# A change to a kernel

A Trainium2 kernel in Tile. Each change is traced through the code before it is run; then its result is given, and at the end why.

## The inputs

From the reference program:

~~~python
D_MODEL = 1024
BATCH = 1
SEQ = 256
DEPTH = 2
CTX_LEN = 256
GRID_W = 64
M_WIDTH = D_MODEL // 2
M_HEAD_DIM = 128
M_HEADS = M_WIDTH // M_HEAD_DIM
N_WIDTH = D_MODEL - M_WIDTH
N_HEAD_DIM = 64
N_HEADS = N_WIDTH // N_HEAD_DIM
MIX_WIDTH = M_WIDTH + N_WIDTH
G_COLS = 4 * M_HEADS
Q_COLS = 2 * M_WIDTH + N_WIDTH
KV_COLS = 2 * M_WIDTH + G_COLS + 2 * N_WIDTH
N_IN = Q_COLS + KV_COLS
CONV_WIDTH = 3
CHUNK = 128
WIN_H = 8
WIN_W = 16
ROPE_AXIS_DIM = M_HEAD_DIM // 2
ROPE_BASE = 10000.0
N_EXPERTS = 16
N_GROUPS = 4
EXPERTS_PER_GROUP = N_EXPERTS // N_GROUPS
TOP_K = 2
MOE_D_FF = 512
NORM_EPS = 1e-6
F_BIAS_LO = 3.0
F_BIAS_HI = 6.0
kernel_name = "hybrid_mlstm_natten_grouped_moe_dit"
_drawn_inputs = setup_inputs
def setup_inputs(seed: int = 0) -> dict:
    key = jax.random.key(seed)
    ks = jax.random.split(key, 24)
    f32 = jnp.float32
    def nrm(k, shape, s):
        return jax.random.normal(k, shape, f32) * s
    gate_base = jnp.concatenate([jnp.zeros((M_HEADS,), f32), jnp.linspace(F_BIAS_LO, F_BIAS_HI, M_HEADS),
                                 jnp.zeros((M_HEADS,), f32), jnp.linspace(F_BIAS_LO, F_BIAS_HI, M_HEADS)])
    return {
        "x": nrm(ks[0], (BATCH, SEQ, D_MODEL), 1.0),
        "c": nrm(ks[1], (BATCH, D_MODEL), 1.0),
        "ctx": nrm(ks[2], (BATCH, CTX_LEN, D_MODEL), 1.0),
        "c_ctx": nrm(ks[3], (D_MODEL,), 1.0),
        "ada_w": nrm(ks[4], (DEPTH, D_MODEL, 6 * D_MODEL), 0.5 * D_MODEL ** -0.5),
        "ada_b": nrm(ks[5], (DEPTH, 6 * D_MODEL), 0.02),
        "norm1_w": 1.0 + nrm(ks[6], (DEPTH, D_MODEL), 0.02),
        "w_in": nrm(ks[7], (DEPTH, D_MODEL, N_IN), D_MODEL ** -0.5),
        "conv_w": nrm(ks[8], (DEPTH, CONV_WIDTH, 2 * M_WIDTH), CONV_WIDTH ** -0.5),
        "conv_b": nrm(ks[9], (DEPTH, 2 * M_WIDTH), 0.02),
        "gate_b": gate_base[None, :] + nrm(ks[10], (DEPTH, G_COLS), 0.1),
        "mnorm_w": 1.0 + nrm(ks[11], (DEPTH, M_WIDTH), 0.02),
        "rpb": nrm(ks[12], (DEPTH, N_HEADS, 2 * WIN_H - 1, 2 * WIN_W - 1), 0.1),
        "w_out": nrm(ks[13], (DEPTH, MIX_WIDTH, D_MODEL), MIX_WIDTH ** -0.5),
        "norm2_w": 1.0 + nrm(ks[14], (DEPTH, D_MODEL), 0.02),
        "router_w": nrm(ks[15], (D_MODEL, N_EXPERTS), D_MODEL ** -0.5),
        "router_b": nrm(ks[16], (N_EXPERTS,), 0.01),
        "exp_w1": nrm(ks[17], (DEPTH, N_EXPERTS, D_MODEL, MOE_D_FF), D_MODEL ** -0.5),
        "exp_w3": nrm(ks[18], (DEPTH, N_EXPERTS, D_MODEL, MOE_D_FF), D_MODEL ** -0.5),
        "exp_w2": nrm(ks[19], (DEPTH, N_EXPERTS, MOE_D_FF, D_MODEL), MOE_D_FF ** -0.5),
        "final_norm_w": 1.0 + nrm(ks[20], (D_MODEL,), 0.02),
    }
def setup_inputs(seed=0):
    import zlib
    import numpy as np
    out = dict(_drawn_inputs(seed))
    spreads = {}
    factors = {'norm1_w': 8.0, 'conv_b': 44.52, 'mnorm_w': 5.593, 'rpb': 8.0, 'final_norm_w': 8.817}
    for name, (base, spread) in spreads.items():
        noise = np.random.default_rng([zlib.crc32(name.encode()), seed]).standard_normal(out[name].shape)
        drawn = base * np.exp(spread * noise) if base else spread * noise
        out[name] = jnp.asarray(drawn.astype(out[name].dtype))
    for name, factor in factors.items():
        out[name] = (out[name] * factor).astype(out[name].dtype)
    return out
~~~

## The kernel

This version passes the check below. Parts that the changes do not touch are left out, as marked.

~~~python
import itertools
from contextlib import ExitStack
import numpy as np
import concourse.bass as bass
import concourse.tile as tile
from concourse import mybir
from concourse.bass import ds
F32 = mybir.dt.float32
F32R = mybir.dt.float32r
BF = mybir.dt.bfloat16
I32 = mybir.dt.int32
AF = mybir.ActivationFunctionType
# ... lines 13 to 16 left out
P = 128
D = 1024
KT = D // P
# ... lines 20 to 24 left out
NE = 16
# ... lines 26 to 29 left out
T2, T4 = 8, 3
# ... lines 31 to 54 left out
def alternate(a, b):
    gens = [a, b]
    while gens:
        g = gens.pop(0)
        if next(g, None):
            gens.append(g)
# ... lines 61 to 64 left out
class Stream:
# ... lines 66 to 68 left out
    def preload(self, n):
        while n and self.units:
            self.raws.append(self.K.load(self.units.pop(0)))
            n -= 1
    def next(self, ahead=None):
        ahead = self.ahead if ahead is None else ahead
        while len(self.parts) < 1 + ahead and (self.raws or self.units):
            if not self.raws:
                self.preload(1)
            self.parts.append(self.K.split(self.raws[0], 2 * self.q))
# ... lines 79 to 82 left out
class Kernel:
# ... lines 84 to 120 left out
        slots = self.work.tile([P, 512], F32, name="slots_f", tag="t2", bufs=T2)[:, :P]
        nc.gpsimd.iota(slots, pattern=[[1, P]], base=0, channel_multiplier=0,
                       allow_small_or_imprecise_dtypes=True)
        self.slots = p.tile([P, P], F32, name="slots")
# ... lines 125 to 142 left out
    def load_x(self, g):
        self.nc.sync.dma_start(self.X[:, g], self.a["x" if g > 1 else "ctx"][g % 2 * P:(g % 2 + 1) * P])
# ... lines 145 to 147 left out
        t = pool.tile([P, 4, 512], F32, name="raw").rearrange("p a b -> p (a b)")
        (queue or self.nc.sync).dma_start(t, src)
        return t.rearrange("p (k n) -> p k n", n=n)
    def split(self, raw, k, n=2):
        pool = self.hilos[self.nhilo % len(self.hilos)]
        self.nhilo += 1
        hi = pool.tile([P, 2, 512], F32R, name="whi")
        lo = pool.tile([P, 2, 512], F32R, name="wlo")
        self.nc.scalar.copy(hi[:, :n], raw[:, k:k + n])
        self.nc.vector.tensor_tensor(lo[:, :n], raw[:, k:k + n], hi[:, :n].bitcast(F32), op=ALU.subtract)
        return hi, lo
    def ps(self, dt=F32):
        return self.psum.tile([P, 512], dt, name="ps")
# ... lines 161 to 165 left out
    def ada_bias(self, l, c, n, step):
# ... lines 167 to 169 left out
        self.nc.sync.dma_start(b[0:2 * n], bass.AP(tensor=src.tensor, offset=src.offset + l * 6 * D + c * 512,
# ... lines 171 to 179 left out
    def ada_norm1(self, l, out, raws):
# ... lines 181 to 187 left out
        A = self.pers.tile([P, KT, 2], F32, name=f"n1A{l}")
        out[l] = (A, S)
        for half in range(2):
# ... lines 191 to 212 left out
    def ada_rows(self, l):
# ... lines 214 to 222 left out
        ps = acc
        nc.tensor.matmul(ps[:32], self.selrow, part, start=True, stop=True)
        nc.scalar.copy(self.mods[:32], ps[:32])
# ... lines 226 to 228 left out
        ps = self.ps()
# ... lines 230 to 232 left out
    def rstd(self, src, n, width, name):
        nc = self.nc
        ss = self.work.tile([P, 16], F32, name="ss" + name)
        junk = self.work.tile([P, 1024], F32, name="junk", tag="t4", bufs=T4)
# ... lines 237 to 242 left out
    def rstd_row(self, g):
        nc = self.nc
        ss = self.work.tile([P, 4], F32, name="n2q", bufs=4)
        junk = self.work.tile([P, 1024], F32, name="junk", tag="t4", bufs=T4)
        for half in range(2):
            s = slice(half * 512, (half + 1) * 512)
            self.squared = nc.scalar.activation(junk[:, s], self.X[:, g, s], AF.Square, accum_out=ss[:, half:half + 1])
        nc.vector.tensor_scalar(ss[:, 2:3], ss[:, 0:1], 1.0 / D, EPS, op0=ALU.mult, op1=ALU.add)
        self.summed = nc.vector.scalar_tensor_tensor(ss[:, 2:3], ss[:, 1:2], 1.0 / D, ss[:, 2:3], op0=ALU.mult,
# ... lines 252 to 254 left out
    def norm1_T(self, r_, use, rows=None):
# ... lines 256 to 258 left out
        for i in range(2):
            r = rows[i] if rows else self.rstd_row(g0 + i)
            xs.append([self.work.tile([P, 512], F32, name="xs", tag="t2", bufs=T2) for _ in range(2)])
            nc.vector.tensor_scalar(xs[i][0], self.X[:, g0 + i, :512], r, None, op0=ALU.mult)
            nc.scalar.mul(xs[i][1], self.X[:, g0 + i, 512:], r)
# ... lines 264 to 271 left out
    def norm1_mod(self, l, k, r_, src):
        nc = self.nc
        A, S = self.ada_out[l]
# ... lines 275 to 319 left out
    def proj_gates(self, l, out):
        nc = self.nc
        v8 = lambda t: t.rearrange("p a b -> p (a b)")[:, :KT * P].rearrange("p (k m) -> p k m", k=KT)
        w = v8(self.raw.tile([P, 4, 512], F32, name="raw"))
        nc.sync.dma_start(w, self.a["w_gates"][l])
        yield True
        hi = v8(self.hilo.tile([P, 2, 512], F32R, name="whi"))
        lo = v8(self.hilo.tile([P, 2, 512], F32R, name="wlo"))
        nc.scalar.copy(hi, w)
        nc.vector.tensor_tensor(lo, w, hi.bitcast(F32), op=ALU.subtract)
        ps = self.ps()
        out.append(ps)
# ... lines 332 to 337 left out
    def conv(self, l, accs, dst, ctx, k_side):
        nc, w = self.nc, self.work
        g0 = 0 if ctx else 1
        Y = []
        for i, ps in enumerate(accs):
# ... lines 343 to 350 left out
            Y.append(y)
        yield True
        for i, y in enumerate(Y):
# ... lines 354 to 369 left out
    def gates(self, l, got):
        nc, w, m = self.nc, self.work, self.mix
        ps = got[0]
        gb = w.tile([64, 2], F32, name="gb")
        nc.gpsimd.dma_start(gb, self.a["gate_cols"][l])
        I = w.tile([P, 512], F32, name="gI", tag="t2", bufs=T2)[:64]
# ... lines 376 to 380 left out
        nc.scalar.copy(I[0:4], ps[0:4])
        nc.scalar.copy(v2(I[32:36]), v(ps[32:36]))
        nc.scalar.copy(Fr[0:4], ps[64:68])
        nc.scalar.copy(v2(Fr[32:36]), v(ps[96:100]))
        R = 36
        I, Fr = I[:R], Fr[:R]
# ... lines 387 to 420 left out
        nc.scalar.copy(WI[:R], wf)
        nc.vector.tensor_tensor(WI[64:64 + R], wf, WI[:R].bitcast(F32), op=ALU.subtract)
        yield True
        at = w.tile([P, 512], F32, name="gat", tag="t2", bufs=T2)[:64]
        nc.gpsimd.memset(at, 0.0)
        nc.scalar.copy(at[0:4], a[0:4])
        nc.scalar.copy(v2(at[32:36]), v(a[32:36]))
# ... lines 428 to 432 left out
        yield "rows"
# ... lines 434 to 451 left out
    def mlstm_head(self, h, lat_only):
# ... lines 453 to 455 left out
        tiles = (2, 3) if lat_only else (0, 1, 2, 3)
# ... lines 457 to 459 left out
        for d in range(2):
# ... lines 461 to 469 left out
            DT.append(dt)
# ... lines 471 to 473 left out
            WT.append(wt)
# ... lines 475 to 479 left out
            WB.append(wb)
# ... lines 481 to 490 left out
        for d in range(2):
            kw = w.tile([P, 4, P], F32, name="kw", tag="t2", bufs=T2)
            nc.vector.tensor_tensor(kw, pk.rearrange("p (g t) -> p g t", g=4), bcast(WT[d], [P, 4, P]), op=ALU.mult)
            KW.append(kw)
# ... lines 495 to 497 left out
        for d in range(2):
# ... lines 499 to 509 left out
            CS.append(C)
# ... lines 511 to 539 left out
    def attention(self, l, tiles, done):
# ... lines 541 to 543 left out
        def scores(g, i):
            lat = g >= 2
            n, s = 512 if lat else 256, slice(g * P, (g + 1) * P)
            if i == 0:
                st[g] = [w.tile([P, 8], F32, name="asum"), None]
            if lat and i % 2 == 0:
                self.B = w.tile([P, 64, 4, 4], F32, name="rpbt", tag="t4", bufs=T4)
# ... lines 551 to 562 left out
            for j in range(2):
                h, S = 2 * i + j, psS[j]
                if lat:
# ... lines 566 to 571 left out
                nc.vector.tensor_reduce(mx, S[:, :n], axis=AX.X, op=ALU.max, negate=True)
                p = w.tile([P, 512], F32, name="pr", tag="t2", bufs=T2)
                nc.scalar.activation(p[:, :n], S[:, :n], AF.Exp, bias=mx, accum_out=st[g][0][:, h:h + 1])
                out.append(p)
            return out
        def turn(g, i, ps):
# ... lines 578 to 580 left out
            for j, p in enumerate(ps):
# ... lines 582 to 585 left out
                (nc.vector.tensor_copy if j and i % 2 else nc.scalar.copy)(t[:, :n], pT[:, :n])
                out.append(t)
# ... lines 588 to 608 left out
        ps, ts = {}, {}
# ... lines 610 to 617 left out
    def transposed(self, src, dst_hi, dst_lo, s, full=None):
        nc = self.nc
        n = src.shape[1] // P
        for kg in range(0, n, 4):
# ... lines 622 to 626 left out
            nc.scalar.copy(dst_hi[:, kg:kg + m, s], p3)
            nc.vector.tensor_tensor(dst_lo[:, kg:kg + m, s], p3, dst_hi[:, kg:kg + m, s].bitcast(F32),
                                    op=ALU.subtract)
    def mixer(self, l):
        nc, tc, a = self.nc, self.tc, self.a
        last = l == DEPTH - 1
        tiles = (2, 3) if last else (0, 1, 2, 3)
        tok = slice(256, 512) if last else slice(0, 512)
        mp = lambda n, side=None: tc.tile_pool(name=f"{n}{l}", bufs=1, side=side, reuse_waits="tile")
        with mp("mixA") as m:
# ... lines 637 to 658 left out
            with mp("mixN") as mn:
# ... lines 660 to 675 left out
                fill = chain(self.proj_T(st, tok, ev_nq), self.proj_T(st, slice(0, 512), ev_nk),
                             self.proj_tok(st, range(4), lambda g, ps: nc.scalar.copy(self.nv[:, g], ps)))
# ... lines 678 to 696 left out
                def mo():
# ... lines 698 to 704 left out
                    mt.extend((m.tile([P, KT, 512], F32R, name="hh"), m.tile([P, KT, 512], F32R, name="hl")))
# ... lines 706 to 708 left out
                def natt_done(g, pO, pR):
                    s = slice(g * P, (g + 1) * P)
                    r = self.work.tile([P, 512], F32, name="nrs", tag="t2", bufs=T2)
                    nc.scalar.copy(r, pR)
# ... lines 713 to 715 left out
                    nc.scalar.copy(mt[0][:, 4:8, s], t3)
# ... lines 717 to 731 left out
    def mixer_front(self, l, got, pg, st, tok):
# ... lines 733 to 745 left out
        def conv(acc, dst, ctx, k_side):
            convs.append(self.conv(l, acc, dst, ctx, k_side))
# ... lines 748 to 750 left out
        v = self.proj_tok(st, range(4), lambda g, ps: nc.scalar.copy(
            self.vt[:, g, :, 0:128], ps.rearrange("p (h e) -> p h e", h=4)))
        if l == 0:
            def xT(k, r_):
                return (self.qT, self.kT)[k // 4][:, k % 4:k % 4 + 2, slice(0, 256) if r_ else slice(256, 512)]
            def keep(r_):
                return lambda k, p3: (nc.scalar.copy if k % 4 else nc.vector.tensor_copy)(xT(k, r_), p3)
# ... lines 758 to 805 left out
        rows = False
        for _ in q:
            rows = rows or next(gates) == "rows"
        for i, _ in enumerate(k):
            if i == 0:
                next(convs[0])
            for _ in range(l + 1):
                rows = rows or next(gates) == "rows"
        while not rows:
            rows = next(gates) == "rows"
# ... lines 816 to 828 left out
    def out_proj(self, l, tiles, mh, ml, pool):
# ... lines 830 to 839 left out
        def add(half, g, acc):
            t = self.work.tile([P, 512], F32, name="ypr", tag="t2", bufs=T2)
            nc.vector.tensor_tensor(t, acc, mb[int(g < 2)], op=ALU.mult)
            x = self.X[:, g, half * 512:(half + 1) * 512]
            nc.vector.tensor_tensor(x, x, t, op=ALU.add)
        def square(half, g):
            junk = self.work.tile([P, 512], F32, name="junk2", tag="t2", bufs=T2)
            nc.scalar.activation(junk, self.X[:, g, half * 512:(half + 1) * 512], AF.Square,
# ... lines 848 to 851 left out
        def mod2(half):
            for r in kinds:
                mb[r] = pool.tile([P, 512], F32, name=f"mb{r}")
                nc.scalar.copy(mb[r], self.mod_bcast(self.mods, 2, half, r))
# ... lines 856 to 902 left out
    def open_right(self, name, l, bufs):
        p = self.tc.tile_pool(name=f"{name}{l}", bufs=bufs, side="right", reuse_waits="tile")
        self.right.append(p)
# ... lines 906 to 909 left out
    def zero_rows(self):
        nc = self.nc
        self.yd = self.dram.tile([2 * T, D], F32, name="yd")
# ... lines 913 to 916 left out
    def norm2_cols(self, l, tiles):
# ... lines 918 to 923 left out
        self.A2 = {r: self.X[:, 0] if l else m.tile([P, D], F32, name=f"A2{r}") for r in kinds}
        self.S2 = {r: self.X[:, 1] if l else m.tile([P, D], F32, name=f"S2{r}") for r in kinds}
        if l:
            self.h2h = m.tile([P, nt, D], F32R, name="h2h")
            self.h2l = m.tile([P, nt, D], F32R, name="h2l")
        else:
            self.hd = self.dram.tile([nt * P, D], F32, name="hd")
# ... lines 931 to 934 left out
        for r in kinds:
            nc.gpsimd.dma_start(self.A2[r], self.row_bcast("norm2_w", l * D, D))
# ... lines 937 to 941 left out
        A = m.tile([P, KT, 2], F32, name="A2c")
        S = m.tile([P, KT, 2], F32, name="S2c")
        for half in range(2):
# ... lines 945 to 964 left out
    def norm2_mods(self, r):
        nc = self.nc
        for half in range(2):
# ... lines 968 to 970 left out
            nc.scalar.copy(self.S2[r][:, s], self.mod_bcast(self.mods, 3, half, r))
    def norm2_turn(self, g, kg):
        nc = self.nc
        pt = self.ps()
        for j in range(4):
            k = kg * 4 + j
            nc.tensor.transpose(pt[:, j * P:(j + 1) * P], self.X[:, g, k * P:(k + 1) * P], self.ident)
        hT = self.work.tile([P, 4, P], F32, name="h2T", tag="t2", bufs=T2)
        self.turned = (nc.scalar.copy if kg else nc.vector.tensor_copy)(hT, pt.rearrange("p (k t) -> p k t", k=4))
        self.h2T[g, kg] = hT
    def norm2_logits(self, l, g, kg):
# ... lines 982 to 992 left out
        nc.vector.tensor_scalar(q[:, 0:1], self.ss2[:, 0, g:g + 1], 1.0 / D, EPS, op0=ALU.mult, op1=ALU.add)
        nc.vector.scalar_tensor_tensor(q[:, 1:2], self.ss2[:, 1, g:g + 1], 1.0 / D, q[:, 0:1], op0=ALU.mult, op1=ALU.add)
# ... lines 995 to 1001 left out
    def norm2_rows(self, l, g):
        nc, w = self.nc, self.work
        r, i = int(g < 2), g - 2 if l else g
        h2 = w.tile([P, D], F32, name="h2", tag="t4", bufs=T4)
        for half in range(2):
            s = slice(half * 512, (half + 1) * 512)
            spare = g == 3 and half == 1 or g == 2 and l == 0
            if spare:
                nc.scalar.mul(h2[:, s], self.X[:, g, s], self.r2[:, g:g + 1])
                nc.gpsimd.tensor_tensor(h2[:, s], h2[:, s], self.A2[r][:, s], op=ALU.mult)
            else:
                nc.vector.scalar_tensor_tensor(h2[:, s], self.X[:, g, s], self.r2[:, g:g + 1], self.A2[r][:, s],
# ... lines 1014 to 1016 left out
        if l:
            nc.scalar.copy(self.h2h[:, i], h2)
# ... lines 1019 to 1036 left out
    def load_rows(self, u):
# ... lines 1038 to 1042 left out
        rows = []
        for i, n in enumerate(("whi", "wlo")):
            t = pool.tile([P, 2, 512], F32, name=n)
            self.nc.sync.dma_start(t.rearrange("p k n -> p (k n)"), u[:, i * 1024:(i + 1) * 1024])
            rows += [t[:, 0], t[:, 1]]
        return rows
    def prefetch(self, n, queue=None):
        while len(self.loaded) < n:
# ... lines 1051 to 1053 left out
            self.loaded.append(self.load_rows(u) if self.whole else self.load(u, queue))
# ... lines 1055 to 1058 left out
    def moe(self, l):
        nc, tc, a = self.nc, self.tc, self.a
        tiles = (2, 3) if l else (0, 1, 2, 3)
        nt = len(tiles)
        with tc.tile_pool(name=f"moe{l}", bufs=1, reuse_waits="tile") as m, \
                tc.tile_pool(name=f"moe2{l}", bufs=2, reuse_waits="tile") as m2, \
# ... lines 1065 to 1081 left out
            self.mb5, self.side = {}, []
            def mod5():
                for r in ((0,) if l else (1, 0)):
                    self.mb5[r] = self.X[:, 0] if l else self.moeA.tile([P, D], F32, name="S20" if r else "S21")
                    for half in range(2):
                        nc.scalar.copy(self.mb5[r][:, half * 512:(half + 1) * 512],
# ... lines 1088 to 1110 left out
    def route_tile(self, l, i):
# ... lines 1112 to 1117 left out
        V.tensor_reduce(mx, lg, axis=AX.X, op=ALU.max, negate=True)
# ... lines 1119 to 1126 left out
        V.tensor_reduce(gs, pr, axis=AX.X, op=ALU.max)
        V.tensor_reduce(gm, gs, axis=AX.X, op=ALU.max)
        V.scalar_tensor_tensor(key[:, 0:4], gs, gm, self.rank16[:, 0:4], op0=ALU.is_equal, op1=ALU.mult)
        V.tensor_reduce(k1, key[:, 0:4], axis=AX.X, op=ALU.max)
# ... lines 1131 to 1133 left out
        for j in range(2):
            c = t("col2", [2])
            V.tensor_reduce(c[:, 0:1], sel, axis=AX.X, op=ALU.max)
            V.scalar_tensor_tensor(key, sel, c[:, 0:1], self.rank16, op0=ALU.is_equal, op1=ALU.mult)
            V.tensor_reduce(c[:, 1:2], key, axis=AX.X, op=ALU.max)
# ... lines 1139 to 1143 left out
        if not l:
            nc.scalar.mul(R["val"][:, i, :, 0], O, self.tokp[:, i:i + 1])
            nc.scalar.copy(R["val"][:, i, 1, 1], O[:, 1])
        G = nc.gpsimd
# ... lines 1148 to 1153 left out
    def route_slots(self, l, i):
# ... lines 1155 to 1158 left out
        else:
            both = self.moeA.tile([P, 2, NE], F32, name="rt_both", bufs=2)
            V.tensor_tensor(both, R["O"][:, i], bcast(self.earlier(i)[:, None, :], [P, 2, NE]), op=ALU.mult)
            V.tensor_reduce(R["slot"][:, i], both, axis=AX.X, op=ALU.add)
# ... lines 1163 to 1199 left out
    def count(self):
# ... lines 1201 to 1206 left out
        V.tensor_reduce(cm, pp, axis=AX.X, op=ALU.max)
# ... lines 1208 to 1216 left out
    def expert_in(self, x, acc):
        nc = self.nc
        acc.extend((self.ps(), self.ps()))
# ... lines 1220 to 1243 left out
    def expert_out(self, aT, py, start, stop):
        nc = self.nc
        ah, al = aT
        w2 = self.take(2)
        for half in range(2):
            for k2 in range(2):
                hi, lo = self.split(w2[half], k2 * 2)
                for kk in range(2):
                    k = k2 * 2 + kk
                    nc.tensor.matmul(py[half], ah[:, k], hi[:, kk], start=start and k == 0, stop=False)
                    nc.tensor.matmul(py[half], al[:, k], hi[:, kk], start=False, stop=False)
                    nc.tensor.matmul(py[half], ah[:, k], lo[:, kk], start=False, stop=stop and k == 3)
                self.aside()
    def aside(self):
        if self.side and next(self.side[0], None) is None:
            self.side.pop(0)
    def pipeline(self, x_of, gate_of, done, per, between=None):
        gens, accs = {}, {}
        def begin(e):
            accs[e] = []
            gens[e] = self.expert_in(x_of(e), accs[e])
            next(gens[e])
        begin(0)
        run(gens[0])
        for e in range(NE):
            if e + 1 < NE:
                begin(e + 1)
            aT = self.expert_act(accs[e], gate_of(e), 1 if e + 1 < NE else 2)
            if between and e + 1 == NE:
                between()
            if e % per == 0:
                py = [self.ps(), self.ps()]
            self.expert_out(aT, py, e % per == 0, e % per == per - 1)
            if e + 1 < NE:
                run(gens[e + 1])
            if e % per == per - 1:
                done(e, py)
    def experts(self, l, nt, R, hd, yd, mod5):
        nc, tc, m, m2 = self.nc, self.tc, self.m, self.m2
        ntok = nt * P
        idx, d = self.dispatch()
        XG = [self.moeA.tile([P, D], F32, name=n) for n in ("A20", "S20", "A21")]
        for x in XG:
            nc.gpsimd.memset(x, 0.0)
        scats = []
        gat = lambda e: self.gather(hd, idx[:, 0, e:e + 1], ntok, XG[e % 3]) if e < NE else None
        gat(0)
        gat(1)
        held = self.routed, self.turned
        self.count()
        with tc.issue_after(self.routed_mm.ins), tc.issue_after(self.routed.ins):
            run(self.fill)
        self.overflow(l, nt, R, hd, yd)
        oht = R["oh"].bitcast(F32)
        Y, kept, lat, halves = {}, [], {}, [slice(0, 512), slice(512, 1024)]
        def x_of(e):
            gat(e + 2)
            x = []
            for half in halves:
                x.append([m2.tile([P, 4, P], F32R, name=n, bufs=3) for n in ("xh", "xl")])
                self.transposed(XG[e % 3][:, half], *x[-1], slice(0, P))
            return x
        def done(e, py):
            if e == NE - 1:
                return combine(py)
            if e == NE - 2:
                return first(py)
            y = self.work.tile([P, D], F32, name="y", tag="t4", bufs=T4)
            for half in range(2):
                nc.scalar.copy(y[:, half * 512:(half + 1) * 512], py[half])
            sc = self.scatter(yd, idx[:, 1, e:e + 1], ntok, y)
            for o in scats:
                self.tc.declare_no_dep(sc.ins, o.ins, reason="other rows")
            scats.append(sc)
            if e == NE - 3:
                self.prefetch(6)
                with tc.issue_after(sc.ins):
                    self.prefetch(8, nc.gpsimd)
                mod5()
                for j in range(2):
                    for i in range(nt):
# ... lines 1325 to 1360 stand in the diff
            self.lat_rows = [self.rstd_row(g) for g in (2, 3)]
            self.lat_done = self.squared, self.summed, self.powed
# ... lines 1363 to 1375 stand in the diff
        nc, tc, m, m2 = self.nc, self.tc, self.m, self.m2
        V, X = nc.vector, self.X
        halves = [slice(0, 512), slice(512, 1024)]
        G, W, A, Y = {}, {}, {}, {}
        slots1 = m.tile([P, 2, B], F32, name="slots1")
        V.tensor_scalar(slots1, self.slots.rearrange("p (b s) -> p b s", b=2), 1.0, None, op0=ALU.add)
        def gather(ps, n, k, oh, b, es):
            i = 0
            for src in (self.h2h, self.h2l):
                for j in range(nt):
                    nc.tensor.matmul(ps[:, n], src[:, j, k * P:(k + 1) * P],
                                     oh[:, j, b, es].rearrange("p e s -> p (e s)"), start=i == 0,
                                     stop=i == 2 * nt - 1, skip_group_check=True)
                    i += 1
        def group(g):
            oh = m2.tile([P, nt, 2, 4, B], F32R, name="goh")
            og = m2.tile([P, nt, 4, B], F32, name="gog")
            for i in range(nt):
                for e in range(4):
                    self.routed = V.tensor_scalar(oh[:, i, :, e], slots1, R["sg"][:, i, 4 * g + e:4 * g + e + 1], None,
                                                  op0=ALU.is_equal)
            yield True
            xT = m2.tile([P, KT, 4, B], F32, name="xT")
            for k in range(0, KT, 2):
                ps = self.ps()
                for kk in range(2):
                    gather(ps, slice(kk * 256, kk * 256 + 256), k + kk, oh, 0, slice(0, 4))
                (nc.scalar.copy if k % 4 else V.tensor_copy)(xT[:, k:k + 2],
                                                             ps.rearrange("p (k e s) -> p k e s", k=2, e=4))
                yield True
            for i in range(nt):
                nc.gpsimd.tensor_tensor(og[:, i], oh[:, i, 1].bitcast(F32),
                                        bcast(R["gate"][:, i, 4 * g:4 * g + 4, None], [P, 4, B]), op=ALU.mult)
            two = lambda i, pr: oh[:, i, 0, 2 * pr:2 * pr + 2].rearrange("p e s -> p (e s)").bitcast(F32)
            ps = self.ps()
            for pr in range(2):
                for i in range(nt):
                    nc.tensor.matmul(ps[:, 4 * pr:4 * pr + 4], two(i, pr), R["gate"][:, i, 4 * g:4 * g + 4],
                                     start=i == 0, stop=i == nt - 1, skip_group_check=True)
            gate = m2.tile([P, 2, 4], F32, name="ggate")
            V.tensor_copy(gate, ps[:, 0:8].rearrange("p (r e) -> p r e", r=2))
            ps = self.ps()
            oht = m2.tile([P, 2, nt, P], F32R, name="goht")
            for pr in range(2):
                for i in range(nt):
                    j = pr * nt + i
                    nc.tensor.transpose(ps[:, j * P:(j + 1) * P], two(i, pr), self.ident)
            nc.scalar.copy(oht, ps.rearrange("p (r i t) -> p r i t", r=2, i=nt))
            G[g] = oh, og, xT, oht, gate
            yield True
        def pair(o, k, x, wa, wb, n):
            for c, wt in ((0, wa), (B, wb)):
                nc.tensor.matmul(o[c:c + B], x, wt, start=k == 0, stop=k == n - 1, tile_position=(0, c),
                                 skip_group_check=True)
        def inner(x, w, ks, ps, odd=0):
            for k in ks:
                pair(ps, k, x(k), w[2 * (k // 4) + 1 - odd][k % 4], w[2 * (k // 4) + odd][k % 4], KT)
        def act(ps, odd=0, gate=None):
            a, b = slice(odd * B, odd * B + B), slice(B - odd * B, 2 * B - odd * B)
            s = self.work.tile([P, 512], F32, name="s1", tag="t2", bufs=T2)
            nc.scalar.activation(s[a], ps[b], AF.Silu)
            if gate is None:
                V.tensor_tensor(s[a], ps[a], s[a], op=ALU.mult)
            else:
                V.scalar_tensor_tensor(s[a], ps[a], gate[a], s[a], op0=ALU.mult, op1=ALU.mult)
            return s[a], self.ident[a, a]
        def turn(s, ident):
            pt = self.ps()
            for j in range(4):
                nc.tensor.transpose(pt[:, j * B:(j + 1) * B], s[:, j * P:(j + 1) * P], ident)
            aT = m2.tile([P, 4, B], F32, name="aT")
            nc.scalar.copy(aT, pt[:, :4 * B].rearrange("p (k s) -> p k s", k=4))
            return aT
        def outer(aT, w):
            py = self.ps()
            for k in range(4):
                pair(py, k, aT[:, k], w[4][k], w[5][k], 4)
            return py
        def rows(y, py):
            for c, s in zip((0, B), halves):
                V.tensor_tensor(y[:, s], py[c:c + B], self.mb5[0][c:c + B, s], op=ALU.mult)
        def extra(e):
# ... lines 1458 to 1463 left out
            nc.scalar.copy(x, ps.rearrange("p (k s) -> p k s", k=KT))
# ... lines 1465 to 1471 left out
            nc.scalar.copy(oht, ps[:B, :nt * P])
            y = self.work.tile([P, D], F32, name="y", tag="t4", bufs=T4)[:B]
            rows(y, outer(aT, W[e]))
            for i in range(nt):
                for h, s in enumerate(halves):
                    nc.tensor.matmul(acc[i][h], oht[:, i * P:(i + 1) * P], y[:, s], start=False, stop=False,
                                     skip_group_check=True)
        def combine(n, last=False):
            oht = G[n // 2][3][:, n % 2]
            for i in range(nt):
                for h, s in enumerate(halves):
                    if last:
                        nc.tensor.matmul(acc[i][h], oht[:, i].bitcast(F32), Y[n][:, s], start=False, stop=True,
                                         skip_group_check=True)
                    else:
                        for part in Y[n]:
                            nc.tensor.matmul(acc[i][h], oht[:, i], part[:, s], start=False, stop=False,
                                             skip_group_check=True)
        def parts(n):
            t = Y[n]
            yh = self.work.tile([P, D], F32R, name="gyh", tag="t4", bufs=T4)
            yl = self.work.tile([P, D], F32R, name="gyl", tag="t4", bufs=T4)
            nc.scalar.copy(yh, t)
            V.tensor_tensor(yl, t, yh.bitcast(F32), op=ALU.subtract)
            Y[n] = yh, yl
        def final(i, x):
            ss = self.work.tile([P, 4], F32, name="n2q", bufs=4)
            o = [self.work.tile([P, 512], F32, name="fin", tag="t2", bufs=T2) for _ in range(2)]
            for h, s in enumerate(halves):
                junk = self.work.tile([P, 512], F32, name="junk2", tag="t2", bufs=T2)
                nc.scalar.activation(junk, x[h], AF.Square, accum_out=ss[:, h:h + 1])
                V.tensor_tensor(o[h], x[h], X[:, 1, s], op=ALU.mult)
            V.tensor_scalar(ss[:, 2:3], ss[:, 0:1], 1.0 / D, EPS, op0=ALU.mult, op1=ALU.add)
            V.scalar_tensor_tensor(ss[:, 2:3], ss[:, 1:2], 1.0 / D, ss[:, 2:3], op0=ALU.mult, op1=ALU.add)
# ... lines 1506 to 1508 left out
            for h, s in enumerate(halves):
# ... lines 1510 to 1515 left out
        acc = [[self.ps() for _ in halves] for _ in range(nt)]
        for i in range(nt):
            for h, s in enumerate(halves):
                nc.tensor.matmul(acc[i][h], self.ident, X[:, 2 + i, s], start=True, stop=False, skip_group_check=True)
# ... lines 1520 to 1523 left out
        nc.gpsimd.dma_start(X[:, 1], self.row_bcast("final_norm_w", 0, D))
# ... lines 1525 to 1527 left out
        for e in range(NE):
# ... lines 1529 to 1535 left out
            if e % 4 == 0 and e + 4 < NE:
                self.side.append(group(e // 4 + 1))
# ... lines 1538 to 1545 left out
            if not odd:
                Y[n] = self.work.tile([P, D], F32, name="yp", tag="t4", bufs=T4)
            py = outer(aT, W.pop(e))
            rows(Y[n][odd * B:odd * B + B], py)
# ... lines 1550 to 1559 left out
        for i in range(nt):
            for h, s in enumerate(halves):
                (V.tensor_copy if h else nc.scalar.copy)(X[:, 2 + i, s], acc[i][h])
        v = nc.values_load(R["cnt"][0:1, 0:1], min_val=0, max_val=nt * P)
        with tc.If(v > P):
            self.overflow_rows(l, nt, R)
            for i in range(nt):
                final(i, [X[:, 2 + i, s] for s in halves])
    def add_mod5(self, y, g, half):
# ... lines 1569 to 1571 left out
        nc.vector.tensor_tensor(t, y, self.mb5[int(g < 2)][:, s], op=ALU.mult)
        nc.vector.tensor_tensor(self.X[:, g, s], self.X[:, g, s], t, op=ALU.add)
    def overflow_expert(self, l, e, src, idx, ntok, gate):
        nc, m, m2, a = self.nc, self.m, self.m2, self.a
        xg = self.work.tile([P, D], F32, name="oxg", tag="t4", bufs=T4)
        nc.gpsimd.memset(xg, 0.0)
        self.gather(src, idx, ntok, xg)
        xT = self.work.tile([P, KT, P], F32, name="oxT", tag="t4", bufs=T4)
# ... lines 1580 to 1587 left out
        for n in range(2):
# ... lines 1589 to 1593 left out
            hps.append(ps)
# ... lines 1595 to 1602 left out
        y = self.work.tile([P, D], F32, name="oy", tag="t4", bufs=T4)
        for half in range(2):
# ... lines 1605 to 1609 left out
            nc.scalar.copy(y[:, half * 512:(half + 1) * 512], ps)
# ... lines 1611 to 1620 left out
                f = m.tile([P, NE, 3], F32, name="of")
# ... lines 1622 to 1632 left out
    def overflow_rows(self, l, nt, R):
        nc, tc, m, m2 = self.nc, self.tc, self.m, self.m2
        V, ntok = nc.vector, nt * P
        hd = self.dram.tile([ntok, D], F32, name="ghd")
        yd = self.dram.tile([2 * ntok, D], F32, name="gyd")
        z = self.work.tile([P, D], F32, name="oz", tag="t4", bufs=T4)
# ... lines 1639 to 1641 left out
        slot = m.tile([P, nt, 2], F32, name="g_slot")
        val = m.tile([P, nt, 2, 3, NE], F32, name="g_val")
        for i in range(nt):
            h2 = self.work.tile([P, D], F32, name="oh2", tag="t4", bufs=T4)
            V.tensor_tensor(h2, self.h2h[:, i].bitcast(F32), self.h2l[:, i].bitcast(F32), op=ALU.add)
            nc.sync.dma_start(hd[i * P:(i + 1) * P], h2)
            for c in range(2):
                O = R["O"][:, i, c]
                V.tensor_tensor(val[:, i, c, 0], O, R["sg"][:, i], op=ALU.mult)
                V.tensor_reduce(slot[:, i, c:c + 1], val[:, i, c, 0], axis=AX.X, op=ALU.add)
# ... lines 1652 to 1686 left out
    def build(self):
        nc, tc, a = self.nc, self.tc, self.a
        with tc.tile_pool(name="pers", bufs=1) as self.pers, \
                tc.tile_pool(name="raw", bufs=RAW) as self.raw, \
                tc.tile_pool(name="hilo", bufs=2) as self.hilo, \
                tc.tile_pool(name="work", bufs=2) as self.work, \
                tc.tile_pool(name="psum", bufs=8, space=PSUM) as self.psum, \
# ... lines 1694 to 1697 left out
            self.X = self.pers.tile([P, 4, D], F32, name="X")
# ... lines 1699 to 1702 left out
            for l in range(DEPTH):
                self.mixer(l)
                self.dump(f"xm{l}", self.X)
                self.moe(l)
                self.dump(f"xo{l}", self.X)
# ... lines 1708 to 1738 left out
def _layout(inputs):
# ... lines 1740 to 1745 left out
    o["ada_w"] = units(g["ada_w"]).transpose(0, 4, 1, 3, 2, 5).reshape(2, 12, 2, P, 2048).copy()
# ... lines 1747 to 1790 left out
~~~

## The check

Each version is built for the chip and then run in the instruction-level simulator with its race detector on. The run must end, and the outputs must be finite and agree with the reference within bounds. A version can fail by a data race, a semaphore race, a deadlock, NaN or inf, wrong values, a read of memory that it has not written, or a refusal by the build. The simulator fills memory that was never written with NaN and refuses most reads of bytes that still belong to an earlier tile. Tile gives a tile its slot at its first write; tiles of one tag take their slots in the order in which the code first writes them, while other ready work may be reordered; a deadlock over slots is found when the kernel is built.

## Change 1, to the kernel above

~~~diff
--- before.py
+++ after.py
@@ -1325,36 +1325,31 @@
                         nc.vector.tensor_scalar(R["oh"][:, i, j], self.slots, float(1 + i * P),
                                                 d[:, 0, NE - 2 + j:NE - 1 + j], op0=ALU.add, op1=ALU.is_equal)
         def first(py):
-            kept.append(modulated(py, XG[(NE + 1) % 3], XG[NE % 3]))
-            for g in (2, 3):
+            kept.extend(modulated(py, XG[(NE + 1 - r) % 3], r) for r in range(2))
+            for g in (2, 3, 0, 1):
                 read(g)
                 for s in halves:
                     y = Y[g][:, 0, s]
                     nc.gpsimd.tensor_tensor(y, y, Y[g][:, 1, s], op=ALU.add)
-                    nc.vector.tensor_tensor(y, y, self.mb5[0][:, s], op=ALU.mult)
+                    nc.vector.tensor_tensor(y, y, self.mb5[int(g < 2)][:, s], op=ALU.mult)
                     nc.vector.tensor_tensor(self.X[:, g, s], self.X[:, g, s], y, op=ALU.add)
-            for g in (0, 1):
-                read(g)
-                for s in halves:
-                    y = Y[g][:, 0, s]
-                    nc.gpsimd.tensor_tensor(y, y, Y[g][:, 1, s], op=ALU.add)
-        def modulated(py, t, y):
+        def modulated(py, t, r):
             for half, s in enumerate(halves):
-                nc.vector.tensor_tensor(t[:, s], py[half], self.mb5[0][:, s], op=ALU.mult)
-                nc.scalar.copy(y[:, s], py[half])
-            return t, y
+                nc.vector.tensor_tensor(t[:, s], py[half], self.mb5[r][:, s], op=ALU.mult)
+            return t
         def rows(ps, j, src, g, s):
             nc.tensor.matmul(ps, oht[:, g, j], src[:, s], start=j == 0, stop=j == 1)
             return ps
         def between():
             for g in (2, 3):
                 for s in halves:
-                    lat[g, s.start] = rows(self.ps(), 0, kept[0][0], g, s)
+                    lat[g, s.start] = rows(self.ps(), 0, kept[0], g, s)
         def read(g):
             Y[g] = self.rawB.tile([P, 4, 512], F32, name="raw").rearrange("p (c h) n -> p c (h n)", c=2)
             self.yread = nc.sync.dma_start(Y[g], yd.rearrange("(c i p) d -> i p c d", c=2, p=P)[g])
         def combine(py):
-            t, y = modulated(py, *(self.work.tile([P, D], F32, name=n, tag="t4", bufs=T4) for n in ("ylat", "y")))
+            new = lambda r: modulated(py, self.work.tile([P, D], F32, name="y", tag="t4", bufs=T4), r)
+            t = new(0)
             for g in (2, 3):
                 for s in halves:
                     nc.vector.tensor_tensor(self.X[:, g, s], self.X[:, g, s], rows(lat[g, s.start], 1, t, g, s), op=ALU.add)
@@ -1363,13 +1358,11 @@
             with ExitStack() as behind:
                 for i in self.lat_done:
                     behind.enter_context(tc.issue_after(i.ins))
+                y = new(1)
                 for g in (0, 1):
                     for s in halves:
-                        z = Y[g][:, 0, s]
-                        ps = rows(rows(self.ps(), 0, kept[0][1], g, s), 1, y, g, s)
-                        nc.vector.tensor_tensor(z, z, ps, op=ALU.add)
-                        nc.gpsimd.tensor_tensor(z, z, self.mb5[1][:, s], op=ALU.mult)
-                        nc.gpsimd.tensor_tensor(self.X[:, g, s], self.X[:, g, s], z, op=ALU.add)
+                        ps = rows(rows(self.ps(), 0, kept[1], g, s), 1, y, g, s)
+                        nc.vector.tensor_tensor(self.X[:, g, s], self.X[:, g, s], ps, op=ALU.add)
         with tc.issue_after(held[0].ins), tc.issue_after(held[1].ins):
             self.pipeline(x_of, lambda e: d[:, 1, e:e + 1], done, 1, between)
     def experts_blocks(self, l, nt, R, mod5):
~~~

### Trace

1. The hunks in the diff's order.
 - `first`: `kept` gets two tiles instead of one pair: `XG[(NE + 1 - r) % 3]` for r = 0, 1, each filled with `py * self.mb5[r]`. The separate loop over g = 0, 1 is merged into one loop over (2, 3, 0, 1), which multiplies by `self.mb5[int(g < 2)]` and adds into `X`.
 - `modulated`: takes `r`, writes one tile on VectorE, drops the ScalarE copy of `py`.
 - `between`: `kept[0][0]` becomes `kept[0]`.
 - `combine`: `new(r)` allocates from `work`, tag `t4`; `t = new(0)`.
 - Tail of `combine`: `y = new(1)` inside `issue_after`; `ps` from `kept[1]` and `y` is added straight into `X`. The multiply by `mb5[1]` after the matmuls is gone.

2. Indices. NE = 16. r = 0 gives 17 % 3 = 2, r = 1 gives 16 % 3 = 1, so `kept` is `XG[2]`, `XG[1]`, the same two tiles as before. At e = 14 `first(py)` runs. Expert 13 used `XG[1]`, expert 14 `XG[2]`, expert 15 uses `XG[0]`; `gat(e)` is None from e = 16. No gather overwrites the kept tiles; the earlier transposes that read them come before in the trace and Tile orders the write after read. `kept.extend` consumes the generator at once, r = 0 then r = 1, so the closure sees the right `r`. Closed.

3. Algebra. Context rows need X + mb5[1] * (Y0 + Y1 + sum over j of oht_j.T @ y_j). The modulation is per column of D and the one-hot matmul mixes rows, so scaling each source row by `mb5[1]` before the matmul gives the same value, provided `mb5[1]` is equal on all partitions; the old code multiplied token rows by it and the latent path already scales sources by `mb5[0]`. With g < 2 the index is 1, context; `load_x` places ctx in g 0, 1. Values close.

4. Operand rules. `py[half]` is PSUM, read by VectorE with one SBUF operand: one PSUM input, legal. The add of `ps` to `X` runs on VectorE, also one PSUM input. GpSimd keeps only SBUF operands. Matmul sources remain F32 tiles of [P, D]. Closed.

5. Who writes `mb5[1]`, and in which slot? `mod5` reads `for r in ((0,) if l else (1, 0)):` and `self.mb5[r] = self.X[:, 0] if l else self.moeA.tile([P, D], F32, name="S20" if r else "S21")`. For this path (l = 0) `mb5[1]` is a `moeA` tile of tag `S20`, `mb5[0]` one of tag `S21`. The gather buffers are `XG = [self.moeA.tile([P, D], F32, name=n) for n in ("A20", "S20", "A21")]`. So `XG[1]` and `mb5[1]` are tiles of the same pool and the same tag, `S20`.

6. Does that tag have one slot or two? The `open_right` call that opens `moeA` is left out. In printed lines, `rt_both` asks this pool for `bufs=2` explicitly, which would be idle under a default of 2, and the reuse of the names A20, S20, A21, S21 across uses is the way 4 KiB slots are shared. One slot is the reading that the printed lines support.

7. The order before the change with one slot. `XG[1]` gets its slot at its memset. `mod5()` is traced in `done` at e = 13, so the copies into `mb5[1]` need the `S20` slot after `XG[1]` is released. `XG[1]` is released after its last accessor: written as `y` in `first` by `nc.scalar.copy(y[:, s], py[half])`, read last by the matmuls on `kept[0][1]` in `combine`. None of those needs `mb5[1]`. The write waits on `py`, the matmuls on `XG[1]`, the last `y` and `oht`. `nc.vector.tensor_tensor(z, z, ps, op=ALU.add)` frees the PSUM tiles without `mb5[1]` too. Only then does `mb5[1]` enter the slot, and the GpSimd multiply `z * mb5[1]` follows. That explains why context rows were held unmodulated. It is consistent.

8. The order after the change. In `first` at e = 14, r = 1: `nc.vector.tensor_tensor(t[:, s], py[half], self.mb5[1][:, s], op=ALU.mult)` with t = `XG[1]`. This instruction accesses `XG[1]`, so it is among the accessors on which its release depends. It reads `mb5[1]`, so it depends on the ScalarE copies in `mod5`. Those copies are the first writes of `mb5[1]`, which need the `S20` slot, which is freed by the release of `XG[1]`.
 The chain: copy into `mb5[1]` → waits for release of `XG[1]` → waits for the multiply into `XG[1]` (and the reads of `kept[1]` in `combine`) → waits for the copy into `mb5[1]`. It is a cycle.

9. Can reordering open it? All three edges are data or slot dependencies, not queue positions. Could `XG[1]` be released before `first`, its bytes then reused? The release depends on all accessors in the traced program, including the late write through the same tile object, and the passing code relied on that late access too. `mod5` at e = 13 cannot obtain another slot under a single one. No priority helps.

10. Remaining places. `mb5[0]` has tag `S21`, which `XG` does not use, so r = 0 has no such loop. In `first` the multiplies for g = 0, 1 by `mb5[1]` and, in `combine`, `new(1)` also need `mb5[1]` and are caught behind the same cycle. The `t4` tag (three slots): t, two `junk` tiles, then `y`; y takes a slot once one of them is freed, and their accesses depend on nothing later. No own fault. PSUM: `py` of e = 14 stays held by the blocked multiply, another stall with the same cause.

11. Weighing. Values, shapes and operands hold. The slot cycle over `S20` between `XG[1]` and `mb5[1]` is present on every schedule if the tag has one slot, and is met when the kernel is built. The one uncertainty is the omitted `bufs` of `moeA`. The forecast is a deadlock over slots found by the build.

Verdict before the run: it deadlocks (chance of passing: 8 in 100).

### Result

The version deadlocked.

~~~text
DeadlockException: Deadlock detected!
Tile S20_6638 (needed by I-6641, InstTensorCopy from kernel.py::1087) is waiting for a slot of tag 'S20' (without tag= or offset=, a tile's tag is its name) of pool 'moeA0' (bufs=1); all of that tag's slots are held by S20_3540.
Tile whi_6907 (needed by I-6909, InstTensorCopy from kernel.py::156) is waiting for a slot of tag 'whi' (without tag= or offset=, a tile's tag is its name) of pool 'hilo0' (bufs=1); all of that tag's slots are held by whi_6877.
Tile raw_6965 (needed by I-6966, InstDMACopy from kernel.py::324) is waiting for a slot of tag 'raw' (without tag= or offset=, a tile's tag is its name) of pool 'raw' (bufs=3); all of that tag's slots are held by raw_6636, raw_6961, raw_6963.
Tile ps_6875 (needed by I-6881, InstMatmult from kernel.py::1253) is waiting for a slot of tag 'ps' (without tag= or offset=, a tile's tag is its name) of pool 'psum' (bufs=8); all of that tag's slots are held by ps_6639, ps_6642, ps_6732, ps_6733, ps_6867, ps_6869, ps_6871, ps_6873.
If the tiles on a line above must be live at the same time, raise bufs= for their tag or give some of them another tag.
  line 1780, in kernel: with tile.TileContext(nc, schedule_with_timeline_sim=True) as tc:
~~~

## Trying a fix

Step 8 found this cycle: S20_6638 is `mb5[1]`, S20_3540 is `XG[1]`, and `moeA0` has bufs=1 for the tag. The repair must keep r = 1 out of `XG[1]`; `XG[0]`, tag `A20`, was last read by expert 15's transposes, traced before `first`.

~~~diff
--- before.py
+++ after.py
@@ -1326,5 +1326,5 @@
                                                 d[:, 0, NE - 2 + j:NE - 1 + j], op0=ALU.add, op1=ALU.is_equal)
         def first(py):
-            kept.extend(modulated(py, XG[(NE + 1 - r) % 3], r) for r in range(2))
+            kept.extend(modulated(py, XG[(NE + 1 + r) % 3], r) for r in range(2))
             for g in (2, 3, 0, 1):
                 read(g)
~~~

The indices become 2 and 0. `XG[1]` is then last read by expert 13's transposes, before `mod5`, so the S20 slot frees without `mb5[1]`. The write into `XG[0]` waits only for expert 15's transposes, traced at `begin(15)`, and no gather follows. No tile is added. The risk is a left-out user of the A20 slot, or a second stall over PSUM that the first hid; both seem unlikely. Chance of passing: 87 in 100.

The patched version passed the check.

The run confirms that with r = 1 in `XG[0]` the build ends and the check passes; the patched version was not run on a chip. The patch cures the fault for the check and keeps the whole change. It gives up one freedom: the r = 1 product must follow expert 15's transposes. The forecast's "waits only for" is too narrow: the write also needs `py` and `mb5[1]`. Naming the `mb5[1]` tile "A20" in `mod5` is another place, untested, so the forecast's "must keep r = 1 out of `XG[1]`" is too strict: it is enough that the two tiles do not wait for one another over one slot.

## Why change 1 failed

A one-slot tag passes to its next tile only after every access to the tile that holds it, later writes included. The rule comes from Tile's release, which depends on all accessors.

The passing kernel also kept a tile in `XG[1]`, but filled it by `nc.scalar.copy(y[:, s], py[half])` and multiplied by `mb5[1]` only after the matmuls, so the slot could be freed first.

On a chip. The build stops while the instructions are being ordered, so no program exists and nothing reaches a chip.

The trace in hindsight. The forecast was right for the right cause. Step 8 decided it, with step 5 pairing the two "S20" tiles; both hold. Step 6 rested on a left-out `open_right` call and inferred one slot from `rt_both`; the message settles it as `bufs=1`. Step 3's equal rows of `mb5` across partitions rests on a helper that is not printed; the patched version, which also modulates before the matmuls, supports it. The PSUM stall in step 10 fits the `ps` line.

To carry over. When a reused scratch tile is filled from a new operand, compare the pool and tag of both: with one slot, no access to the tile that holds it, read or write, may depend on the later tile that must take that slot. With more slots the same deadlock comes when every tile that holds one waits so.
